# A change to a kernel

A Trainium2 kernel in Tile. Each change is traced through the code before it is run; then its result is given, and at the end why.

## The inputs

From the reference program:

~~~python
D_MODEL = 1024
BATCH = 1
SEQ = 512
DEPTH = 2
N_A = DEPTH // 2
N_B = DEPTH - N_A
EPS = 1e-6
D_FF = ((8 * D_MODEL + 3 * 256 - 1) // (3 * 256)) * 256
SSM_EXPAND = 2
D_INNER = SSM_EXPAND * D_MODEL
SSM_HEADDIM = 64
SSM_HEADS = D_INNER // SSM_HEADDIM
SSM_STATE = 128
SSM_GROUPS = 4
SSM_HPG = SSM_HEADS // SSM_GROUPS
CONV_W = 4
SSD_CHUNK = 256
D_XBC = D_INNER + 2 * SSM_GROUPS * SSM_STATE
D_SSM_IN = D_INNER + D_XBC + SSM_HEADS
NSA_HEADS = 16
NSA_KV_HEADS = 4
NSA_GROUP = NSA_HEADS // NSA_KV_HEADS
NSA_HEAD_DIM = 64
CMP_BLOCK = 32
CMP_STRIDE = 16
CMP_HIDDEN = 256
SEL_BLOCK = 64
N_SEL = 16
WINDOW = 512
Q_BLOCK = 128
N_BRANCH = 3
D_NSA_Q = NSA_HEADS * NSA_HEAD_DIM + NSA_HEADS * N_BRANCH
D_KV = 6 * NSA_KV_HEADS * NSA_HEAD_DIM
ROPE_THETA = 500000.0
ROT_DIMS = NSA_HEAD_DIM // 4
DEPTH_2 = 1
CHUNK = 64
GDN_HEADS = 4
GDN_HEAD_DIM = 128
GDN_WIDTH = GDN_HEADS * GDN_HEAD_DIM
GDN_CONV = 4
SB_HEADS = 8
SB_HEAD_DIM = 64
SB_WIDTH = SB_HEADS * SB_HEAD_DIM
def setup_inputs(seed=0):
    out = dict(first_inputs(seed))
    for name, value in second_inputs(seed + 1).items():
        if name != "x":
            out[name + "_2"] = value
    return out
def setup_inputs(seed=0):
    import zlib
    import numpy as np
    out = dict(_drawn_inputs(seed))
    spreads = {}
    factors = {'cmp_pos_k': 6.69,
     'norm_mix_pre_2': 4.022,
     'gdn_norm_w_2': 59.022,
     'norm_mix_post_2': 19.195,
     'norm_ffn_pre_2': 54.252,
     'norm_ffn_post_2': 103.796}
    for name, (base, spread) in spreads.items():
        noise = np.random.default_rng([zlib.crc32(name.encode()), seed]).standard_normal(out[name].shape)
        drawn = base * np.exp(spread * noise) if base else spread * noise
        out[name] = __import__('jax').numpy.asarray(drawn.astype(out[name].dtype))
    for name, factor in factors.items():
        out[name] = (out[name] * factor).astype(out[name].dtype)
    return out
~~~

## The kernel

This version passes the check below. Parts that the changes do not touch are left out, as marked.

~~~python
import math
from contextlib import ExitStack
import numpy as np
import concourse.bass as bass
import concourse.tile as tile
from concourse import mybir
F32 = mybir.dt.float32
FR = mybir.dt.float32r
I32 = mybir.dt.int32
AF = mybir.ActivationFunctionType
ALU = mybir.AluOpType
AX = mybir.AxisListType
# ... lines 13 to 27 left out
def layout(i):
# ... lines 29 to 103 left out
    for s in (1, 2, 4, 8, 16, 32):
        m = (r // s % 2 == 1) & (q // s == r // s - 1)
        gb.append(np.stack([m & (p[:, None] < 64), m & (p[:, None] >= 64)], axis=1))
        if s == 1:
            gm.append(m)
# ... lines 109 to 117 left out
class Kern:
    def __init__(self, ctx, tc, A):
        self.tc, self.nc, self.A = tc, tc.nc, A
        nc = self.nc
        P = lambda name, bufs, **k: ctx.enter_context(tc.tile_pool(name=name, bufs=bufs, **k))
        self.const = P("const", 1)
        self.s8 = P("s8", 12)
        self.rawp = P("rawp", 3)
        self.wp = P("wp", 4)
        self.t2 = P("t2", 5)
        self.sm = P("small", 4)
        self.dp = P("dp", 1, space=bass.MemoryType.DRAM)
        self.psB = P("psb", 3, space=PSUM)
# ... lines 131 to 135 left out
        self.identR = c.tile([128, 128], FR, name="identR")
        self.ones = c.tile([128, 128], F32, name="ones")
        self.maskR = c.tile([128, 128], FR, name="maskR")
# ... lines 139 to 141 left out
        nc.scalar.activation(out=self.identR, in_=self.ident, func=AF.Copy)
        m = self.t2.tile([128, 512], F32, name="mtmp", tag="t2")
        nc.sync.dma_start(out=m[:, 0:128], in_=A["k_mask"])
        nc.scalar.activation(out=self.maskR, in_=m[:, 0:128], func=AF.Copy)
# ... lines 146 to 156 left out
        nc.sync.dma_start(out=self.cs, in_=A["c"].to_broadcast([128, 1024]))
# ... lines 158 to 163 left out
    def psum(self, a, c=0, d=0):
        self.psx.close()
        self.psA, self.psC, self.psD = [
            self.psx.enter_context(self.tc.tile_pool(name=f"ps{nm}", bufs=n, space=PSUM)) if n else None
            for nm, n in (("a", a), ("c", c), ("d", d))]
    def touch(self, t):
        c = t[(slice(None),) + (0,) * (len(t.shape) - 2) + (slice(0, 1),)]
# ... lines 171 to 175 left out
    def add_job(self, gen):
        if not self.jobs:
            self.hold = 10
        self.jobs.append(gen)
# ... lines 180 to 205 left out
    def mm3(self, out, lh, ll, rh, rl, first, last):
        mm = self.nc.tensor.matmul
        mm(out, lhsT=lh, rhs=rh, start=first, stop=False)
        mm(out, lhsT=lh, rhs=rl, start=False, stop=False)
        mm(out, lhsT=ll, rhs=rh, start=False, stop=last)
    def rsqrt(self, out, ss, mult, alloc=None):
# ... lines 212 to 252 left out
    def start(self, weights):
# ... lines 254 to 261 left out
        for kt in range(8):
            k = slice(kt, kt + 1)
# ... lines 264 to 271 left out
            ps = self.psB.tile([128, 4, 128], F32, name="psT", tag="at")
# ... lines 273 to 276 left out
            nc.scalar.activation(out=v, in_=ps, func=AF.Identity, scale=G[:, k], bias=T[:, k])
            t = hT[kt // 2][:, :, :, kt % 2]
            self.split(t[:, 0], t[:, 1], v)
            if kt < len(weights):
                src, n = weights[kt]
                tiles.append((self.wload(src, 8 * n), self.psA.tile([128, 512], F32, name="p0", tag="mm")[0:n], n))
                done.append(0)
# ... lines 284 to 300 left out
    def rows(self, col, alpha=1.0):
# ... lines 302 to 306 left out
        for h in range(2):
            ps = self.psB.tile([128, 512], F32, name="psg", tag="at")
            s = slice(512 * h, 512 * h + 512)
# ... lines 310 to 342 left out
    def norm_T(self, i, sets):
        nc = self.nc
        tk = slice(128 * i, 128 * i + 128)
        for q in range(2):
            ps = self.psB.tile([128, 4, 128], F32, name="psT", tag="at")
# ... lines 348 to 351 left out
            for G, T, hT in sets:
                v = self.t2.tile([128, 4, 128], F32, name="v", tag="t2")
                for k in range(4):
# ... lines 355 to 357 left out
                    else:
                        nc.scalar.activation(out=v[:, k], in_=ps[:, k], func=AF.Identity,
                                             scale=G[:, kt:kt + 1], bias=T[:, kt:kt + 1])
# ... lines 361 to 363 left out
    def proj_T(self, hT, w, out, ncol=128, blocks=slice(0, 4), kts=range(8)):
        out = out.rearrange("p (b t) -> p b t", t=128)[:, blocks]
        for kt in kts:
            a, h = slice(kt * ncol, kt * ncol + ncol), hT[kt // 2][:, :, blocks, kt % 2]
            self.mm3(out, w[:, 0, a], w[:, 1, a], h[:, 0], h[:, 1], kt == 0, kt == 7)
    def proj_halves(self, hT, srcs):
        tiles = [(self.wload(src, 8 * n, self.nc.gpsimd),
                  self.psA.tile([128, 512], F32, name="p0", tag="mm")[0:n], n) for src, n in srcs]
        for h in range(2):
            for w, ps, n in tiles:
                self.proj_T(hT, w, ps, n, slice(2 * h, 2 * h + 2))
        return [ps for _, ps, _ in tiles]
    def out_chunk(self, gT, ws, nk, sink):
        for i in range(4):
            tk = slice(128 * i, 128 * i + 128)
            pss = []
            for h in range(2):
                ps = self.psA.tile([128, 512], F32, name="pso", tag="mm")
                for k in range(nk):
                    w, g = ws[k], gT[k // 2]
                    a = slice(h * 512, h * 512 + 512)
                    self.mm3(ps, g[:, 0, k % 2, tk], g[:, 1, k % 2, tk], w[:, 0, a], w[:, 1, a],
                             k == 0, k == nk - 1)
                pss.append(ps)
            sink(i, pss)
    def post(self, i, y, gp, alpha=1.0):
        nc = self.nc
        rs = self.neg_rstd(y, alpha * alpha / 1024, 1)
        nc.gpsimd.tensor_tensor(out=y, in0=y, in1=gp, op=ALU.mult)
        nc.vector.scalar_tensor_tensor(out=self.x[i], in0=y, scalar=rs, in1=self.x[i], op0=ALU.mult, op1=ALU.add)
    def ffn(self, l, hT, gc, after):
        nc, A = self.nc, self.A
        ysum = self.new_y()
        chunks = [(0, 2), (2, 4), (6, 4), (10, 4), (14, 4), (18, 4)]
        for ci, (t0, nk) in enumerate(chunks):
            gT = self.new_g()
            if ci == 0:
                first = self.proj_halves(hT, [(A["ffn_in"][l, k], 128) for k in range(4)])
            for k in range(nk):
                if ci == 0:
                    pa, pb = first[2 * k:2 * k + 2]
                else:
                    wa, wb = [self.wload(A["ffn_in"][l, 2 * (t0 + k) + j]) for j in range(2)]
                    pa = self.psA.tile([128, 512], F32, name="pa", tag="mm")
                    pb = self.psA.tile([128, 512], F32, name="pb", tag="mm")
                    self.proj_T(hT, wa, pa)
                    self.proj_T(hT, wb, pb)
                g = self.t2.tile([128, 512], F32, name="g", tag="t2")
                nc.scalar.activation(out=g, in_=pa, func=AF.Silu)
                nc.vector.tensor_tensor(out=g, in0=g, in1=pb, op=ALU.mult)
                self.split(gT[k // 2][:, 0, k % 2], gT[k // 2][:, 1, k % 2], g)
            ws = [self.wload(A["ffn_out"][l, t0 + j]) for j in range(nk)]
            if ci == len(chunks) - 1:
                self.flush()
                gp = self.rows(gc)
            self.out_chunk(gT, ws, nk, self.sink(ysum, ci == 0, ci == len(chunks) - 1,
                                                 lambda i: (self.post(i, ysum[i], gp), after(i))))
    def sink(self, ysum, first, last, fin, rstd=None):
        nc = self.nc
        def f(i, pss):
            for h in range(2):
                d = ysum[i][:, 512 * h:512 * h + 512]
                if rstd is not None:
                    r = rstd[:, i:i + 1]
                    if first:
                        nc.vector.tensor_scalar(out=d, in0=pss[h], scalar1=r, scalar2=None, op0=ALU.mult)
                    else:
                        nc.vector.scalar_tensor_tensor(out=d, in0=pss[h], scalar=r, in1=d,
                                                       op0=ALU.mult, op1=ALU.add)
                elif first:
                    nc.vector.tensor_copy(d, pss[h])
                else:
                    nc.vector.tensor_tensor(out=d, in0=pss[h], in1=d, op=ALU.add)
            if last:
                fin(i)
        return f
    def mamba(self, hT, first, gc, after):
        nc, A, tc = self.nc, self.A, self.tc
# ... lines 442 to 448 stand in the diff
            nc.sync.dma_start(out=cb_, in_=A["convb"])
            nc.vector.tensor_scalar(out=cw, in0=cw, scalar1=0.5, scalar2=None, op0=ALU.mult)
            nc.vector.tensor_scalar(out=cb_, in0=cb_, scalar1=0.5, scalar2=None, op0=ALU.mult)
            hp = one.tile([32, 2], F32, name="hp")
            nc.sync.dma_start(out=hp, in_=A["ssm_h"])
            ea = hp[:, 1:2]
            nc.scalar.activation(out=ea, in_=ea, func=AF.Exp)
            dcol = one.tile([128, 16], F32, name="dcol")
            ncol = one.tile([128, 16], F32, name="ncol")
            nc.sync.dma_start(out=dcol, in_=A["ssm_dc"])
            nc.sync.dma_start(out=ncol, in_=A["ssm_nc"])
            xpad = [one.tile([128, 516], F32, name=f"xpad{j}") for j in range(2)]
            for t in xpad:
                nc.vector.memset(t[:, 0:3], 0.0)
            pd = first[0]
            e, rl = [two.tile([128, 512], F32, name=nm, tag="yv")[0:32] for nm in ("sp_e", "sp_r")]
            nc.scalar.activation(out=e, in_=pd, func=AF.Abs, bias=hp[:, 0:1])
            nc.scalar.activation(out=e, in_=e, func=AF.Exp, scale=-1.0)
            nc.vector.tensor_scalar(out=rl, in0=pd, scalar1=hp[:, 0:1], scalar2=0.0, op0=ALU.add, op1=ALU.max)
            acsR = one.tile([64, 512], FR, name="acsR")
            dtok, ntok = [one.tile([128, 4, 32], F32, name=nm) for nm in ("dtok", "ntok")]
            tdt = one.tile([128, 2, 32], F32, name="tdt")
            def decays():
                T2 = lambda nm: self.t2.tile([128, 512], F32, name=nm, tag="t2")[0:32]
                dtT = T2("dtT")
                self.log1p_add(dtT, e, rl, T2)
                acs = T2("acs")
                dta = T2("dta")
                nc.vector.tensor_scalar(out=dta, in0=dtT, scalar1=ea, scalar2=-1.0, op0=ALU.mult, op1=ALU.mult)
                on = T2("on")
                nc.vector.memset(on, 1.0)
                for c in range(2):
                    s = slice(256 * c, 256 * c + 256)
                    nc.vector.tensor_tensor_scan(out=acs[:, s], data0=on[:, s], data1=dta[:, s], initial=0.0,
                                                 op0=ALU.mult, op1=ALU.add)
                nc.scalar.activation(out=acsR[0:32], in_=acs, func=AF.Copy)
                nc.vector.tensor_tensor(out=acsR[32:64], in0=acs, in1=acsR[0:32], op=ALU.subtract)
                pt = self.psB.tile([128, 512], F32, name="pt", tag="at")
                for i in range(4):
                    nc.tensor.transpose(pt[:, 32 * i:32 * i + 32], dtT[:, 128 * i:128 * i + 128], self.ident[0:32, 0:32])
                    nc.tensor.transpose(pt[:, 128 + 32 * i:160 + 32 * i], acs[:, 128 * i:128 * i + 128],
                                        self.ident[0:32, 0:32])
                atok = self.t2.tile([128, 4, 32], F32, name="atok", tag="t2")
                nc.vector.tensor_copy(dtok, pt[:, 0:128])
                nc.vector.tensor_copy(atok, pt[:, 128:256])
                nc.vector.tensor_scalar(out=ntok, in0=pt[:, 128:256], scalar1=-1.0, scalar2=None, op0=ALU.mult)
                pl = self.psB.tile([128, 512], F32, name="pl", tag="at")
                nc.tensor.matmul(pl[:, 0:32], lhsT=self.ident[:, 127:128].to_broadcast([128, 128]), rhs=atok[:, 1],
                                 start=True, stop=True)
                for i in range(2):
                    nc.vector.tensor_tensor(out=tdt[:, i], in0=pl[:, 0:32], in1=ntok[:, i], op=ALU.add)
                nc.scalar.activation(out=tdt, in_=tdt, func=AF.Exp)
                nc.vector.tensor_tensor(out=tdt, in0=tdt, in1=dtok[:, 0:2], op=ALU.mult)
            nx = [0]
            def conv(ps, f, out):
                xq = xpad[nx[0] % 2]
                nx[0] += 1
                acc = self.t2.tile([128, 512], F32, name="cacc", tag="t2")
                nc.scalar.activation(out=xq[:, 3:515], in_=ps, func=AF.Copy)
                nc.scalar.activation(out=acc, in_=ps, func=AF.Identity, scale=cw[:, f, 3:4], bias=cb_[:, f:f + 1])
                for k in (2, 1, 0):
                    nc.vector.scalar_tensor_tensor(out=acc, in0=xq[:, k:k + 512], scalar=cw[:, f, k:k + 1], in1=acc,
                                                   op0=ALU.mult, op1=ALU.add)
                th = self.t2.tile([128, 512], F32, name="cth", tag="t2")
                nc.scalar.activation(out=th, in_=acc, func=AF.Tanh)
                nc.vector.scalar_tensor_tensor(out=out, in0=th, scalar=1.0, in1=acc, op0=ALU.add, op1=ALU.mult)
            pair8 = lambda nm: [[t[:, j] for j in range(4)] for t in
                                [self.touch(self.s8.tile([128, 4, 512], F32, name=nm, tag="s8")) for _ in range(2)]]
            xz = [pair8("xz0")]
            ysum = self.new_y()
            def project(g):
                BT = gpool.tile([128, 512], F32, name="BT", tag="BT")
                CT = gpool.tile([128, 512], F32, name="CT", tag="CT")
                xs, zs = xz[g]
                for t in range(10):
                    if g == 0 and t == 4:
                        decays()
                    if g == 0 and t < 2:
                        ps = first[1 + t]
                    else:
                        w = self.wload(A["ssm_in"][10 * g + t], eng=nc.gpsimd)
                        ps = self.psA.tile([128, 512], F32, name="pp", tag="mm")
                        self.proj_T(hT, w, ps)
                    if t < 2:
                        conv(ps, 16 + 4 * t + g, (BT, CT)[t])
                    elif t < 6:
                        conv(ps, 4 * g + t - 2, xs[t - 2])
                    else:
                        th = self.t2.tile([128, 512], F32, name="cth", tag="t2")
                        nc.scalar.activation(out=th, in_=ps, func=AF.Tanh, scale=0.5)
                        nc.vector.scalar_tensor_tensor(out=zs[t - 6], in0=th, scalar=1.0, in1=ps,
                                                       op0=ALU.add, op1=ALU.mult)
                return BT, CT
            def ssd(g, BT, CT):
                xs, zs = xz[g]
                if g < 3:
                    xz.append(pair8("xz"))
                gT = [self.touch(t) for t in self.new_g()]
                xdt = one.tile([128, 4, 512], F32, name="xdt", tag="xdt")
                xtl = [two.tile([128, 512], F32, name="xtl", tag="yv") for _ in range(2)]
                btk = one.tile([128, 2, 128], F32, name="btk", tag="btk")
                hs = slice(8 * g, 8 * g + 8)
                for i in range(4):
                    ps = self.psB.tile([128, 512], F32, name="px", tag="at")
                    tk = slice(128 * i, 128 * i + 128)
                    for j in range(4):
                        nc.tensor.transpose(ps[:, 128 * j:128 * j + 128], xs[j][:, tk], self.ident)
                    p3 = ps.rearrange("p (h d) -> p h d", d=64)
                    nc.vector.tensor_tensor(
                        out=xdt[:, i].rearrange("p (h d) -> p h d", d=64), in0=p3,
                        in1=dtok[:, i, hs].unsqueeze(2).to_broadcast([128, 8, 64]), op=ALU.mult)
                    if i < 2:
                        nc.vector.tensor_tensor(
                            out=xtl[i].rearrange("p (h d) -> p h d", d=64), in0=p3,
                            in1=tdt[:, i, hs].unsqueeze(2).to_broadcast([128, 8, 64]), op=ALU.mult)
                ps = self.psB.tile([128, 512], F32, name="px", tag="at")
                for i in range(2):
                    nc.tensor.transpose(ps[:, 128 * i:128 * i + 128], BT[:, 128 * i:128 * i + 128], self.ident)
                nc.scalar.activation(out=btk, in_=ps[:, 0:256], func=AF.Copy)
                st = one.tile([128, 512], F32, name="st", tag="st")
                ps = self.psB.tile([128, 512], F32, name="px", tag="at")
                for i in range(2):
                    nc.tensor.matmul(ps, lhsT=btk[:, i], rhs=xtl[i], start=(i == 0), stop=(i == 1))
                nc.scalar.activation(out=st, in_=ps, func=AF.Copy)
                cb = one.tile([128, 2, 384], F32, name="cb", tag="cb")
                for c in range(2):
                    ps = self.psB.tile([128, 512], F32, name="px", tag="at")
                    o = 256 * c
# ... lines 577 to 626 stand in the diff
                                                   op0=ALU.mult, op1=ALU.add)
                    nc.vector.tensor_tensor(out=zs[j], in0=yv, in1=zs[j], op=ALU.mult)
                    if sqs is None:
                        sqs = one.tile([128, 512], F32, name="sqs", tag="sqs")
                        nc.scalar.activation(out=sqs, in_=zs[j], func=AF.Square)
                    else:
                        sq = two.tile([128, 512], F32, name="sq", tag="yv")
                        nc.scalar.activation(out=sq, in_=zs[j], func=AF.Square)
                        nc.vector.tensor_tensor(out=sqs, in0=sq, in1=sqs, op=ALU.add)
                    gh, gl = gT[j // 2][:, 0, j % 2], gT[j // 2][:, 1, j % 2]
                    nc.scalar.activation(out=gh, in_=zs[j], func=AF.Copy, scale=ncol[:, f:f + 1])
                    nc.vector.scalar_tensor_tensor(out=gl, in0=zs[j], scalar=ncol[:, f:f + 1],
                                                   in1=gh, op0=ALU.mult, op1=ALU.subtract)
                ps = self.psB.tile([128, 512], F32, name="px", tag="at")
                for i in range(4):
                    nc.tensor.matmul(ps[:, i:i + 1], lhsT=sqs[:, 128 * i:128 * i + 128], rhs=self.ones[:, 0:1],
                                     start=True, stop=True)
                rg = self.sm.tile([128, 4], F32, name="rg", tag="rg")
                self.rsqrt(rg, ps[:, 0:4], 0.25 / 512)
                nc.vector.tensor_scalar(out=rg, in0=rg, scalar1=0.5, scalar2=None, op0=ALU.mult)
                return gT, rg
            def output(g, gT, rg):
                ws = [self.wload(A["ssm_out"][4 * g + j]) for j in range(4)]
                gp = None
                if g == 3:
                    self.load_x()
                    self.flush()
                    gp = self.rows(gc)
                self.out_chunk(gT, ws, 4, self.sink(ysum, g == 0, g == 3,
                                                    lambda i: (self.post(i, ysum[i], gp), after(i)), rstd=rg))
            bc, todo = project(0), None
            for g in range(4):
                done = ssd(g, *bc)
                if todo is not None:
                    output(g - 1, *todo)
                todo = done
                if g < 3:
                    bc = project(g + 1)
            output(3, *todo)
    def proj_tok(self, hT, srcs, evac):
        ws = [self.wload(s, eng=self.nc.gpsimd) for s in srcs]
        for i in range(4):
            tk = slice(128 * i, 128 * i + 128)
            ps = self.psA.tile([128, 512], F32, name="ptok", tag="mm")[:, 0:256]
            for kt in range(8):
                h, w = hT[kt // 2][:, :, i, kt % 2], ws[kt // 4]
                a = slice((kt % 4) * 256, (kt % 4) * 256 + 256)
                self.mm3(ps, h[:, 0], h[:, 1], w[:, 0, a], w[:, 1, a], kt == 0, kt == 7)
            evac(i, ps)
    def spill_x(self):
        self.xd = self.dp.tile([512, 1024], F32, name="xd", tag="xd")
        for i in range(4):
            self.nc.sync.dma_start(out=self.xd[128 * i:128 * i + 128], in_=self.x[i])
    def nsa(self, hkv, query_input, gc, after):
        nc, A, tc = self.nc, self.A, self.tc
        with ExitStack() as es:
            P = lambda name, bufs: es.enter_context(tc.tile_pool(name=name, bufs=bufs))
            one, two, three, pp = P("n1", 1), P("n2", 2), P("n3", 3), P("npp", 4)
            rope = one.tile([128, 2, 4, 8], F32, name="rope")
            nc.sync.dma_start(out=rope, in_=A["k_rope"])
            cmR = one.tile([128, 4, 32], FR, name="cmR")
            tmp = self.t2.tile([128, 512], F32, name="cmt", tag="t2")
            nc.sync.dma_start(out=tmp[:, 0:128], in_=A["k_cmask"].rearrange("p a b -> p (a b)"))
            nc.scalar.activation(out=cmR, in_=tmp[:, 0:128], func=AF.Copy)
            kcT = one.tile([128, 4, 2, 32], F32, name="kcT")
            vcr = one.tile([128, 4, 64], F32, name="vcr")
            vbd = one.tile([128, 4, 64], F32, name="vbd")
            nc.gpsimd.memset(kcT, 0.0)
            nc.gpsimd.memset(vcr, 0.0)
            nc.gpsimd.memset(vbd, 0.0)
            t2xs = []
            for z in range(2):
                t2x = self.s8.tile([128, 4, 512], F32, name="kc2", tag="s8")
                t2xs.append(t2x)
                nc.vector.memset(t2x[64:128, :, 511:512], 0.0)
                for m, ps in enumerate(self.proj_halves(hkv, [(A["w_kvT"][2 * z + m], 128) for m in range(2)])):
                    for e in range(2):
                        r = slice(64 * e, 64 * e + 64)
                        nc.scalar.activation(out=t2x[0:64, 2 * m + e], in_=ps[r], func=AF.Copy)
                        nc.vector.tensor_copy(t2x[64:128, 2 * m + e, 0:511], ps[r, 1:512])
            for z, nm in enumerate("kv"):
                t2x = t2xs[z]
                pe = two.tile([128, 16], F32, name="pe", tag="pe")
# ... lines 710 to 712 left out
                ph = [self.psB.tile([128, 512], F32, name=f"ph{m}", tag="at") for m in range(2)]
# ... lines 714 to 727 left out
                pb = self.psB.tile([128, 512], F32, name="pbias", tag="at")
                for m in range(2):
                    nc.tensor.matmul(pb[:, m:m + 1], lhsT=pa[:, 128 * m:128 * m + 128], rhs=self.ones[:, 0:1],
                                     start=True, stop=True)
                bias = two.tile([128, 2], F32, name="bias", tag="bias")
                nc.vector.tensor_copy(bias, pb[:, 0:2])
                for m in range(2):
                    u = self.t2.tile([128, 124], F32, name="u", tag="t2")
                    th = self.t2.tile([128, 124], F32, name="th", tag="t2")
                    nc.vector.tensor_scalar(out=u, in0=ph[m][:, 0:124], scalar1=bias[:, m:m + 1], scalar2=0.5,
# ... lines 738 to 741 left out
                pc = self.psB.tile([128, 512], F32, name="pc", tag="at")
# ... lines 743 to 756 left out
            def rot(t):
                x1, x2 = t[:, :, :, 0:8], t[:, :, :, 8:16]
                cs, sn = [rope[:, k].unsqueeze(2).to_broadcast([128, 4, 4, 8]) for k in range(2)]
# ... lines 760 to 765 left out
            def transp(dst, src, i, pool):
                ps = pool[0].tile([128, 4, 128], FR, name="ptr", tag=pool[1])
                for h in range(4):
                    nc.tensor.transpose(ps[:, h], src[:, h], self.identR)
# ... lines 770 to 772 left out
            for b in range(2):
# ... lines 774 to 777 left out
                kT.append([self.s8.tile([128, 4, 512], FR, name=f"kT{b}{k}", tag="s8") for k in range(2)])
                for i in range(4):
                    sh, sl = [self.t2.tile([128, 4, 2, 64], FR, name=f"ks{k}", tag="t2") for k in range(2)]
                    src = kt_[:, i].unsqueeze(2).to_broadcast([128, 4, 2, 64])
# ... lines 782 to 788 left out
                V.append(v)
            w = self.wload(A["w_qg"], 384)
            pg = self.psA.tile([128, 512], F32, name="pg", tag="mm")[0:48]
# ... lines 792 to 794 left out
            ps = self.psA.tile([128, 4, 128], F32, name="pgt", tag="mm")
# ... lines 796 to 799 left out
            def cmp_p(g, qu):
                pss = self.psA.tile([128, 4, 4, 32], F32, name="psc", tag="mm")
                nc.tensor.matmul(pss, lhsT=self.identR, rhs=cmR.unsqueeze(2).to_broadcast([128, 4, 4, 32]),
# ... lines 803 to 815 left out
                nc.vector.tensor_tensor(out=pc.rearrange("p (i j) n -> p i j n", i=4)[:, :, :, 0:31],
                                        in0=pss[:, :, :, 0:31],
                                        in1=m4.unsqueeze(3).to_broadcast([128, 4, 4, 31]), op=ALU.subtract)
                nc.scalar.activation(out=p3, in_=p3, func=AF.Exp)
# ... lines 820 to 825 left out
                nc.vector.tensor_tensor(out=p3, in0=p3, in1=sc.unsqueeze(2).to_broadcast([128, 16, 31]), op=ALU.mult)
                ps = self.psA.tile([128, 512], F32, name="pct", tag="mm")
# ... lines 828 to 833 left out
            def load_q(g):
# ... lines 835 to 838 left out
                for p in range(2):
                    ps = self.psA.tile([128, 512], F32, name="pqu", tag="mm")
# ... lines 841 to 846 left out
                for i in range(4):
# ... lines 848 to 850 left out
                    transp(qs, t, i, (self.psA, "mm") if g else (self.psC, "c"))
# ... lines 852 to 855 left out
            def attend(g, pcT, qs):
# ... lines 857 to 861 left out
                def scores(u):
                    j, b, rows, mx, su, po = u[:6]
                    pr = pp.tile([128, 512], F32, name="pr", tag="pr")
                    u.append(pr)
                    for i in rows:
                        n = 128 * i + 128
                        ps = self.psB.tile([128, 512], F32, name="pss", tag="at")
                        ls = qs[:, j, 128 * i:128 * i + 128]
                        for z in range(2):
                            nc.tensor.matmul(ps[:, 0:n], lhsT=ls, rhs=kT[b][z][:, g, 0:n], start=(z == 0), stop=False)
                        nc.tensor.matmul(ps[:, 128 * i:n], lhsT=self.maskR, rhs=self.identR, start=False, stop=True)
                        nc.vector.tensor_reduce(out=mx[:, b, i:i + 1], in_=ps[:, 0:n], axis=AX.X, op=ALU.max,
                                                negate=True)
                        nc.scalar.activation(out=pr[:, PO[i]:PO[i] + n], in_=ps[:, 0:n], func=AF.Exp,
                                             bias=mx[:, b, i:i + 1], accum_out=su[:, b, i:i + 1])
                def turn(u):
# ... lines 878 to 884 left out
                    u.append(pT)
# ... lines 886 to 892 left out
                def finish(j, su, po, o):
# ... lines 894 to 896 left out
                    nc.vector.tensor_tensor(out=po, in0=po, in1=su.unsqueeze(3).to_broadcast([128, 2, 4, 64]),
# ... lines 898 to 902 left out
                    pc = self.psA.tile([128, 4, 2, 64], F32, name="pcmp", tag="mm")
# ... lines 904 to 912 left out
                def step(u=None):
                    if u is not None:
                        scores(u)
                    groups.append(u)
# ... lines 917 to 940 left out
            for g in range(4):
                oTs.append(attend(g, *qn[g]))
                for n in ((1, 2), (3,), (), ())[g]:
                    qn.append(load_q(n))
# ... lines 945 to 955 left out
    def selector(self, pool, name="sel"):
        sel = pool.tile([64, 32], FR, name=name)
        t = self.t2.tile([128, 512], F32, name="seltmp", tag="t2")
        self.nc.sync.dma_start(out=t[0:64, 0:32], in_=self.A["k_sel"])
        self.nc.scalar.activation(out=sel, in_=t[0:64, 0:32], func=AF.Copy)
        return sel
# ... lines 962 to 964 left out
    def mix2(self, hT, gc, after):
        nc, A, tc = self.nc, self.A, self.tc
        with ExitStack() as outer:
# ... lines 968 to 976 left out
            for mp in range(4):
                wb = [self.wload(A["w_br"][b, mp]) for b in range(3)]
                for z in range(2):
                    m = 2 * mp + z
                    acc = tp.tile([128, 512], F32, name="macc", tag="macc")
                    for b in range(3):
                        w = self.wload(A["gates_in"][8 * b + m])
                        pg = self.psA.tile([128, 512], F32, name="pg", tag="mm")
# ... lines 985 to 987 left out
                        pb = self.psB.tile([128, 512], F32, name="pbr", tag="at")
                        for k in range(4):
                            a = slice((4 * z + k) * 128, (4 * z + k) * 128 + 128)
                            y = ys[b][k // 2]
                            self.mm3(pb, wb[b][:, 0, a], wb[b][:, 1, a], y[:, 0, k % 2], y[:, 1, k % 2], k == 0, k == 3)
                        o = acc if b == 0 else th
                        nc.vector.scalar_tensor_tensor(out=o, in0=th, scalar=1.0, in1=pb, op0=ALU.add, op1=ALU.mult)
# ... lines 995 to 1005 left out
    def gdn_sc(self, hT):
        nc, A, tc = self.nc, self.A, self.tc
        with ExitStack() as es:
            P = lambda name, bufs: es.enter_context(tc.tile_pool(name=name, bufs=bufs))
            one, two, three = P("g1", 1), P("g2", 2), P("g3", 3)
            sel = self.selector(one)
            sel2 = one.tile([64, 4, 192], FR, name="sel2")
            nc.scalar.activation(out=sel2, in_=sel[:, 0:4].unsqueeze(2).to_broadcast([64, 4, 192]), func=AF.Copy)
# ... lines 1014 to 1031 left out
            nc.scalar.activation(out=ea, in_=ea, func=AF.Exp)
# ... lines 1033 to 1045 left out
            nc.scalar.activation(out=e, in_=pd[0:32], func=AF.Abs, bias=hp[:, 0:1])
            nc.scalar.activation(out=e, in_=e, func=AF.Exp, scale=-1.0)
# ... lines 1048 to 1055 left out
            def decays():
# ... lines 1057 to 1065 left out
                nc.scalar.activation(out=row[64:96], in_=g, func=AF.Exp)
                g3 = g.rearrange("p (c t) -> p c t", t=64)
                d3 = T2("gd").rearrange("p (c t) -> p c t", t=64)
                nc.vector.tensor_tensor(out=d3, in0=g3[:, :, 63:64].to_broadcast([32, 8, 64]), in1=g3, op=ALU.subtract)
                nc.scalar.activation(out=row[96:128], in_=d3.rearrange("p c t -> p (c t)"), func=AF.Exp)
                self.rows_hl(gR, g)
                self.rows_hl(eR, row[64:96])
                pt = self.psB.tile([128, 4, 128], F32, name="pt", tag="at")
# ... lines 1074 to 1077 left out
                pl = self.psB.tile([128, 512], F32, name="pl", tag="at")
                for h in range(4):
                    nc.tensor.matmul(pl[:, 8 * h:8 * h + 8], lhsT=sel[:, h:h + 1].to_broadcast([64, 128]),
# ... lines 1081 to 1089 left out
            def project(pr):
                H = heads[pr]
                ssq = self.psC.tile([128, 512], F32, name="ssq", tag="c")[0:32]
                for n in range(6):
# ... lines 1094 to 1099 left out
                    else:
                        w = self.wload(A["gdn_in"][t], eng=self.nc.gpsimd)
                        ps = self.psA.tile([128, 512], F32, name="pp", tag="mm")
# ... lines 1103 to 1119 left out
                for e in range(2):
                    w = self.wload(A["gdn_in"][12 + 2 * pr + e])
                    ps = self.psA.tile([128, 512], F32, name="pp", tag="mm")
# ... lines 1123 to 1132 left out
                for n in range(4):
                    ps = self.psC.tile([128, 512], F32, name="prn", tag="c")
                    nc.tensor.matmul(ps, lhsT=sel[:, n:n + 1].to_broadcast([64, 128]), rhs=rR, start=True, stop=True)
# ... lines 1136 to 1138 left out
            def short(j):
                ps = []
                for v in (0, 2, 1):
                    w = self.wload(A["sc_in"][4 * v + j])
                    p = self.psA.tile([128, 512], F32, name="psc", tag="mm")
                    self.proj_T(hT, w, p)
                    ps.append(p)
# ... lines 1146 to 1164 left out
            ya.append(y8("ya"))
            heads.append([tile8("H"), tile8("H")])
            yc.append(y8("yc"))
            H = project(0)
            for pr in range(2):
                if pr:
                    W = [tile8("W"), tile8("W")]
                    ya.append(y8("ya"))
                    yc.append(y8("yc"))
                self.gdn_pair(pr, H, W, ya[pr], one, two, three, R, sel, sel2, km, kb, kmR, col, beg, glast, gR, eR, nw)
# ... lines 1175 to 1179 left out
    def gdn_pair(self, pr, H, W, y, one, two, three, R, sel, sel2, km, kb, kmR, col, beg, glast, gR, eR, nw):
        nc = self.nc
        hs = slice(2 * pr, 2 * pr + 2)
# ... lines 1183 to 1187 left out
        par = lambda p: slice(64 * p, 64 * p + 64)
        flat = lambda t: t.rearrange("p e i c -> p (e i) c")
        bank = lambda nm: self.psB.tile([128, 2, 4, 64], F32, name=nm, tag="at")
        g4 = gR.rearrange("p (i r c) -> p i r c", i=4, r=2)
        bc = lambda v: col[:, :, v, hs].rearrange("p i e -> p e i").unsqueeze(3).to_broadcast([128, 2, 4, 64])
        dec = []
        for z in range(2):
            ps = bank("pdec")
            nc.tensor.matmul(flat(ps), lhsT=self.identR, rhs=kmR[:, z].unsqueeze(1).to_broadcast([128, 8, 64]),
# ... lines 1197 to 1201 left out
            t = two.tile([128, 2, 4, 64], F32, name=f"dec{z}", tag="dec")
            nc.vector.tensor_tensor(out=t, in0=ps, in1=bc(0), op=ALU.subtract)
            nc.scalar.activation(out=t, in_=t, func=AF.Exp, scale=1.0 - 2.0 * z)
            dec.append(t)
        for e in range(2):
            ps = self.psB.tile([128, 4, 2, 64], F32, name="pkk", tag="at")
            for i in range(4):
                for p in range(2):
                    c = slice(128 * i + 64 * p, 128 * i + 64 * p + 64)
# ... lines 1211 to 1223 left out
        idt = km[:, 0].unsqueeze(1).to_broadcast([128, 8, 64])
        for lv in range(6):
            E = []
            for e in range(2):
                E.append(three.tile([128, 4, 2, 64], F32, name="E", tag="E"))
                nc.gpsimd.tensor_tensor(out=E[e], in0=Am[:, e].unsqueeze(2).to_broadcast([128, 4, 2, 64]),
                                        in1=kb[:, lv].unsqueeze(1).to_broadcast([128, 4, 2, 64]), op=ALU.mult)
            if lv == 0:
                t = two.tile([128, 8, 64], F32, name="E0", tag="dec")
                nc.vector.tensor_tensor(out=t, in0=flat(Am), in1=km[:, 1].unsqueeze(1).to_broadcast([128, 8, 64]),
# ... lines 1234 to 1256 left out
        for e in range(2):
            h = 2 * pr + e
            for src, outs in ((2, ((vb, col[:, :, 1, h]),)), (1, ((kbg, beg[:, :, h]), (kd, col[:, :, 3, h])))):
                ps = self.psB.tile([128, 4, 128], F32, name="ptk", tag="at")
                for i in range(4):
                    nc.tensor.transpose(ps[:, i], H[e][:, src, 128 * i:128 * i + 128], self.ident)
                for o, sc in outs:
                    nc.vector.tensor_tensor(out=o[e], in0=ps, in1=sc.unsqueeze(2).to_broadcast([128, 4, 128]),
                                            op=ALU.mult)
            ps = self.psB.tile([128, 512], F32, name="peg", tag="at")
            nc.tensor.matmul(ps, lhsT=sel[:, h:h + 1].to_broadcast([64, 128]), rhs=eR, start=True, stop=True)
            nc.vector.tensor_tensor(out=H[e][:, 0], in0=H[e][:, 0], in1=ps, op=ALU.mult)
        for e in range(2):
            ps = self.psB.tile([128, 4, 128], F32, name="pw", tag="at")
# ... lines 1271 to 1273 left out
            ps = self.psB.tile([128, 4, 128], F32, name="pu", tag="at")
# ... lines 1275 to 1279 left out
        for c in range(8):
            i, p = c // 2, c % 2
            tk = slice(64 * c, 64 * c + 64)
            for e in range(2):
# ... lines 1284 to 1286 left out
                else:
                    pv = self.psB.tile([128, 128], F32, name="pv", tag="at")
                    nc.tensor.matmul(pv[par(p)], lhsT=wT[e][:, tk], rhs=S[e], start=True, stop=True)
                    vn = two.tile([128, 128], F32, name="vn", tag=f"vn{e}")[par(p)]
                    nc.vector.tensor_tensor(out=vn, in0=u[e][par(p), i], in1=pv[par(p)], op=ALU.subtract)
                if c < 7:
                    pk = self.psB.tile([128, 128], F32, name="pk", tag="at")
                    nc.tensor.matmul(pk, lhsT=kd[e][par(p), i], rhs=vn, start=True, stop=True)
                po = self.psB.tile([128, 128], F32, name="po", tag="at")
# ... lines 1296 to 1298 left out
                if c < 7:
                    Sn = two.tile([128, 128], F32, name="S", tag=f"S{e}")
# ... lines 1301 to 1314 left out
        for e in range(2):
            nc.vector.tensor_tensor(out=ot[e], in0=ot[e], in1=rs[:, e].unsqueeze(2).to_broadcast([128, 4, 128]),
                                    op=ALU.mult)
            ps = self.psB.tile([128, 4, 128], F32, name="pot", tag="at")
# ... lines 1319 to 1324 left out
    def stick(self, hT):
        nc, A, tc = self.nc, self.A, self.tc
        with ExitStack() as es:
            P = lambda name, bufs: es.enter_context(tc.tile_pool(name=name, bufs=bufs))
            one, two, three, four = P("k1", 1), P("k2", 2), P("k3", 3), P("k4", 4)
# ... lines 1330 to 1348 left out
            def load(pr):
                pq = self.psA.tile([128, 512], F32, name="pq", tag="mm")
                self.proj_T(hT, self.wload(A["sb_qk"][pr]), pq)
                pk = self.psA.tile([128, 512], F32, name="pk", tag="mm")
                self.proj_T(hT, self.wload(A["sb_qk"][4 + pr]), pk)
                ql = two.tile([128, 512], FR, name="ql", tag="ql")
                st = []
                for e in range(2):
                    r, o = slice(64 * e, 64 * e + 64), slice(64 - 64 * e, 128 - 64 * e)
# ... lines 1358 to 1365 left out
                    st.append((ks, qs, ql[r], r))
                return st
            st = load(0)
            for pr in range(4):
                po = self.psD.tile([128, 512], F32, name="po", tag="o")
                for e in range(2):
                    ks, qs, ql, r = st[e]
                    hl, att = {}, {}
                    for ui, (q0, segs) in enumerate(units):
                        n = segs[-1][1] + segs[-1][2]
                        pz = self.psB.tile([128, 512], F32, name="pz", tag="at")[:, 0:n]
                        for kt, c0, w in segs:
                            qa = max(q0, 128 * kt)
                            kc = slice(128 * kt, 128 * kt + 128)
# ... lines 1380 to 1383 left out
                        ls = four.tile([128, 512], F32, name="ls", tag="ls")[:, 0:n]
                        nc.scalar.activation(out=ls, in_=pz, func=AF.Abs)
                        nc.scalar.activation(out=ls, in_=ls, func=AF.Exp, scale=-1.0)
                        nc.scalar.activation(out=ls, in_=ls, func=AF.Ln, bias=1.0)
                        nc.vector.scalar_tensor_tensor(out=ls, in0=pz, scalar=0.0, in1=ls,
                                                       op0=ALU.min, op1=ALU.subtract)
                        lm = two.tile([128, 512], F32, name="lm", tag="lm")[:, 0:n]
                        nc.vector.tensor_tensor(out=lm, in0=ls, in1=pz, op=ALU.subtract)
# ... lines 1392 to 1402 left out
                        for kt, c0, w in segs:
# ... lines 1404 to 1406 left out
                            for k in todo:
                                t, b0, bw, qb = hl[k]
                                o = slice(c0 + qb - qa, c0 + qb - qa + bw)
                                for z in range(2):
                                    nc.tensor.matmul(pa[:, o], lhsT=upR if k == kt else onR, rhs=t[:, z, b0:b0 + bw],
                                                     start=(k == kt and z == 0),
                                                     stop=(not diag and k == todo[-1] and z == 1))
                            if diag:
                                nc.tensor.matmul(pa[:, c0:c0 + 128], lhsT=self.identR, rhs=mR, start=False, stop=True)
                        nc.vector.tensor_tensor(out=ls, in0=pa, in1=ls, op=ALU.add)
                        nc.scalar.activation(out=ls, in_=ls, func=AF.Exp)
                        att[ui] = ls
# ... lines 1419 to 1426 left out
                if pr < 3:
                    st = load(pr + 1)
                self.split(yb[pr // 2][:, 0, pr % 2], yb[pr // 2][:, 1, pr % 2], po)
            return yb
    def ffn2(self, hT, gc, after):
        nc, A = self.nc, self.A
        ysum = self.new_y()
        for c in range(8):
# ... lines 1435 to 1437 left out
            for k in range(4):
                if c == 0:
                    pa = first[k]
                else:
                    w = self.wload(A["ff1"][4 * c + k])
                    pa = self.psA.tile([128, 512], F32, name="pa", tag="mm")
# ... lines 1444 to 1465 left out
def build(tc, A, phases=(0, 1, 2)):
    with ExitStack() as ctx:
# ... lines 1468 to 1479 left out
        def boundary(sets):
            made = []
            def after(i):
                if not made:
                    for G, T, nm in sets:
                        made.append((G, T, K.new_hT(nm)))
# ... lines 1486 to 1564 left out
~~~

## The check

Each version is built for the chip and then run in the instruction-level simulator with its race detector on. The run must end, and the outputs must be finite and agree with the reference within bounds. A version can fail by a data race, a semaphore race, a deadlock, NaN or inf, wrong values, a read of memory that it has not written, or a refusal by the build. The simulator fills memory that was never written with NaN and refuses most reads of bytes that still belong to an earlier tile. Tile gives a tile its slot at its first write; tiles of one tag take their slots in the order in which the code first writes them, while other ready work may be reordered; a deadlock over slots is found when the kernel is built.

## Change 1, to the kernel above

~~~diff
--- before.py
+++ after.py
@@ -442,7 +442,10 @@
         with ExitStack() as es:
             P = lambda name, bufs: es.enter_context(tc.tile_pool(name=name, bufs=bufs))
             one, gpool, two = P("m1", 1), P("mg", 2), P("m2", 2)
+            mp = P("mm", 3)
             sel = self.selector(one)
+            tri = one.tile([128, 128], F32, name="tri")
+            nc.vector.tensor_scalar(out=tri, in0=self.maskR, scalar1=-1.0, scalar2=None, op0=ALU.is_ge)
             cw = one.tile([128, 24, 4], F32, name="cw")
             cb_ = one.tile([128, 24], F32, name="cb_")
             nc.sync.dma_start(out=cw, in_=A["convw"])
@@ -577,50 +580,51 @@
                     nc.tensor.matmul(ps[:, 0:256], lhsT=BT[:, o:o + 128], rhs=CT[:, o:o + 256], start=True, stop=True)
                     nc.tensor.matmul(ps[:, 256:384], lhsT=BT[:, o + 128:o + 256], rhs=CT[:, o + 128:o + 256],
                                      start=True, stop=True)
-                    nc.scalar.activation(out=cb[:, c], in_=ps[:, 0:384], func=AF.Copy)
+                    dg = lambda t: t.rearrange("p (b l) -> p b l", b=3)[:, 0::2]
+                    nc.vector.tensor_tensor(out=dg(cb[:, c]), in0=dg(ps[:, 0:384]),
+                                            in1=tri.unsqueeze(1).to_broadcast([128, 2, 128]), op=ALU.mult)
+                    nc.scalar.activation(out=cb[:, c, 128:256], in_=ps[:, 128:256], func=AF.Copy)
+                def decayed(j):
+                    M = []
+                    for q in range(2):
+                        h = 8 * g + 2 * j + q
+                        pb = self.psB.tile([128, 512], F32, name="pb", tag="at")
+                        nc.tensor.matmul(pb, lhsT=sel[:, h:h + 1].to_broadcast([64, 128]), rhs=acsR,
+                                         start=True, stop=True)
+                        m = mp.tile([128, 2, 384], F32, name="m", tag="m")
+                        mb = m.rearrange("p c (b l) -> p c b l", b=3)
+                        for i in range(4):
+                            nc.vector.tensor_scalar(out=mb[:, i // 2, 2 * (i % 2)], in0=pb[:, 128 * i:128 * i + 128],
+                                                    scalar1=ntok[:, i, h:h + 1], scalar2=0.0, op0=ALU.add, op1=ALU.min)
+                        for c in range(2):
+                            nc.scalar.activation(out=mb[:, c, 1], in_=pb[:, 256 * c + 128:256 * c + 256], func=AF.Exp,
+                                                 bias=ntok[:, 2 * c, h:h + 1])
+                        ce = two.tile([128, 256], F32, name="ce", tag="ce")
+                        nc.scalar.activation(out=ce, in_=pb[:, 256:512], func=AF.Exp)
+                        nc.scalar.activation(out=mb[:, :, 0::2], in_=mb[:, :, 0::2], func=AF.Exp)
+                        nc.vector.tensor_tensor(out=m, in0=m, in1=cb, op=ALU.mult)
+                        nc.vector.tensor_tensor(out=ce, in0=ce, in1=CT[:, 256:512], op=ALU.mult)
+                        M.append((m, ce))
+                    return M
                 sqs = None
+                nextM = decayed(0)
                 for j in range(4):
+                    M = nextM
+                    if j < 3:
+                        nextM = decayed(j + 1)
                     py = self.psC.tile([128, 512], F32, name="py", tag="c")
+                    vs = [slice(128 * j + 64 * q, 128 * j + 64 * q + 64) for q in range(2)]
                     for c in range(2):
                         o = 256 * c
-                        M = []
                         for q in range(2):
-                            h = 8 * g + 2 * j + q
-                            pb = self.psB.tile([128, 512], F32, name="pb", tag="at")
-                            ls = sel[:, h:h + 1].to_broadcast([64, 128])
-                            for b0, b1 in ((0, 256), (256, 384)):
-                                nc.tensor.matmul(pb[:, b0:b1], lhsT=ls, rhs=acsR[:, o + b0 // 2:o + 256],
-                                                 start=True, stop=False)
-                                nc.tensor.matmul(pb[:, b0:b0 + 128], lhsT=self.identR, rhs=self.maskR,
-                                                 start=False, stop=True)
-                            m = two.tile([128, 384], F32, name="m", tag=f"m{q}")
-                            nc.scalar.activation(out=m[:, 0:256], in_=pb[:, 0:256], func=AF.Exp,
-                                                 bias=ntok[:, 2 * c, h:h + 1])
-                            nc.scalar.activation(out=m[:, 256:384], in_=pb[:, 256:384], func=AF.Exp,
-                                                 bias=ntok[:, 2 * c + 1, h:h + 1])
-                            nc.vector.tensor_tensor(out=m, in0=m, in1=cb[:, c], op=ALU.mult)
-                            M.append(m)
-                            if c == 1:
-                                pe = self.psB.tile([128, 512], F32, name="pe", tag="at")
-                                nc.tensor.matmul(pe[:, 0:256], lhsT=ls, rhs=acsR[:, 256:512], start=True, stop=True)
-                                ce = one.tile([128, 256], F32, name="ce", tag=f"ce{q}")
-                                nc.scalar.activation(out=ce, in_=pe[:, 0:256], func=AF.Exp)
-                                nc.vector.tensor_tensor(out=ce, in0=ce, in1=CT[:, 256:512], op=ALU.mult)
-                                M.append(ce)
-                        nq = len(M) // 2
+                            nc.tensor.matmul(py[64 * q:64 * q + 64, o:o + 256], lhsT=xdt[:, 2 * c, vs[q]],
+                                             rhs=M[q][0][:, c, 0:256], start=True, stop=False)
                         for q in range(2):
-                            v = slice(128 * j + 64 * q, 128 * j + 64 * q + 64)
-                            nc.tensor.matmul(py[64 * q:64 * q + 64, o:o + 256], lhsT=xdt[:, 2 * c, v],
-                                             rhs=M[nq * q][:, 0:256], start=True, stop=False)
-                        for q in range(2):
-                            v = slice(128 * j + 64 * q, 128 * j + 64 * q + 64)
-                            nc.tensor.matmul(py[64 * q:64 * q + 64, o + 128:o + 256], lhsT=xdt[:, 2 * c + 1, v],
-                                             rhs=M[nq * q][:, 256:384], start=False, stop=(c == 0))
-                        if c == 1:
-                            for q in range(2):
-                                v = slice(128 * j + 64 * q, 128 * j + 64 * q + 64)
-                                nc.tensor.matmul(py[64 * q:64 * q + 64, o:o + 256], lhsT=st[:, v],
-                                                 rhs=M[2 * q + 1], start=False, stop=True)
+                            nc.tensor.matmul(py[64 * q:64 * q + 64, o + 128:o + 256], lhsT=xdt[:, 2 * c + 1, vs[q]],
+                                             rhs=M[q][0][:, c, 256:384], start=False, stop=(c == 0))
+                    for q in range(2):
+                        nc.tensor.matmul(py[64 * q:64 * q + 64, 256:512], lhsT=st[:, vs[q]], rhs=M[q][1],
+                                         start=False, stop=True)
                     f = 4 * g + j
                     yv = two.tile([128, 512], F32, name="yv", tag="yv")
                     nc.vector.scalar_tensor_tensor(out=yv, in0=xs[j], scalar=dcol[:, f:f + 1], in1=py,
~~~

### Trace

1. The hunks, in order.
- Hunk 1: new SBUF pool `mp` ("mm", 3 slots); new tile `tri` [128,128] F32 in `one`, written on VectorE from `self.maskR` with `is_ge`.
- Hunk 2a: the copy into `cb[:, c]` becomes a VectorE multiply by `tri` on blocks 0 and 2 and a ScalarE copy of block 1; the source is `ps`, tag "at".
- Hunk 2b: new `decayed(j)`: per head one `pb` (tag "at", 512 columns), one `m` [128,2,384] (tag "m", pool `mp`), one `ce` [128,256] (tag "ce", pool `two`, 2 slots). The tags `m0`, `m1`, `ce0`, `ce1`, the tile `pe` and the mask matmuls go.
- Hunk 2c: `decayed(j + 1)` is written ahead of the `py` matmuls of trip j; these read `M[q][0][:, c, ...]` and `M[q][1]`; the `st` matmuls move after the `c` loop.

2. Is `tri` the right triangle, from a legal operand? The removed lines added the mask as `matmul(pb[:, b0:b0 + 128], lhsT=self.identR, rhs=self.maskR)`, so `maskR[p, t]` met `acs[t] - acs[p]` before the Exp. It is therefore 0 where kept and strongly negative elsewhere; the values of `k_mask` are in lines left out. `is_ge` with -1.0 gives 1 on the kept entries, in the same orientation. `maskR` is written in `__init__`. A float32r tile as VectorE input already occurs in `in1=acsR[0:32]`; for this opcode the Trainium skill does not say.

3. Is all of `cb` written? `dg` selects blocks 0 and 2, columns 0:128 and 256:384; the ScalarE copy fills 128:256. The matmuls write `ps[:, 0:256]` and `ps[:, 256:384]`, so every column read was written. VectorE takes one PSUM input only. VectorE and ScalarE read one bank; the Trainium skill, "PSUM — Partial Sum Buffer", counts read against read as a collision, and Tile's bank tracking serializes two engines inside one tile, which orders them.

4. Do the indices of `m` match the old values? `pb[p, t] = acs_h[t]` for t in 0:512, exactly one bank of 512 fp32.
- i=0: `mb[:, 0, 0]` from `pb[:, 0:128]`, `ntok[:, 0]`.
- i=1: `mb[:, 0, 2]` from `pb[:, 128:256]`, `ntok[:, 1]`.
- i=2: `mb[:, 1, 0]` from `pb[:, 256:384]`; i=3: `mb[:, 1, 2]` from `pb[:, 384:512]`.
- Block 1: c=0 reads 128:256 with `ntok[:, 0]`; c=1 reads 384:512 with `ntok[:, 2]`.

The old code had columns 0:256 from `acsR[:, o:o + 256]` with `ntok[:, 2 * c]` and 256:384 from `acsR[:, o + 128:o + 256]` with `ntok[:, 2 * c + 1]`. These agree, and all six blocks are written before `out=m, in0=m, in1=cb`.

5. Can an Exp overflow without the additive mask? On the diagonal blocks `op1=ALU.min` with 0.0 caps the argument, so Exp is at most 1, and `tri` inside `cb` zeroes the unwanted half: finite times zero. Block 1 has t later than p in the same chunk, and `acs` falls along the chunk since `dta` is negative. `ce` is Exp of `acs[256:512]`, not positive. No inf arises.

6. Do the PSUM accumulation flags survive? For c=0, q=0 starts on partitions 0:64 and q=1 on 64:128, separate quadrants. The second pair adds onto columns 128:256 and stops. For c=1 the start clears the bank's bits on those quadrants but leaves the finished data in 0:256, then writes 256:512. The `st` matmuls follow and add onto 256:512, where the bits are set. The sequence of `py` matmuls equals the old one and each add lands on set bits.

7. Do 3 slots of tag "m" suffice? Name the tiles m0, m1 (heads of j=0), m2, m3 (j=1). Written order: `decayed(0)` gives m0, m1; at j=0 `decayed(1)` gives m2, m3; then come the `py` matmuls of j=0, the last readers of m0 and m1. m2 takes the third slot. m3 needs m0 released, that is after `rhs=M[0][0][:, 1, 256:384]` of trip 0. A reader standing later in the code than the waiting write raises the question: does that reader need anything that m3 holds up?
- The `py` matmuls of trip 0 need `xdt`, m0, m1 and a slot of tag "c". `xdt` is complete earlier. m0 and m1 are completed by instructions of `decayed(0)`.
- m3's first write is not ready while no slot is free, so the scheduler may place other ready work ahead of it, the `py` matmuls included.
- m3's `pb` holds an "at" slot in the meantime, but `py` comes from `psC`, not `psB`.

No cycle forms at j=0.

8. Do 2 slots of tag "ce" suffice? ce0 and ce1 fill both. ce2's first write, `activation(out=ce, in_=pb[:, 256:512], func=AF.Exp)`, needs ce0 released by `rhs=M[q][1]` of trip 0. That matmul needs `st`, ce0 and the earlier `py` matmuls, none from `decayed(1)`. While ce2 is held up, its `pb` stays live, and so does the `pb` of head 3: 2 of the 3 "at" slots. The `pb` of head 4 may take the third. Heads 0 and 1 allocated theirs first, by tag order, and release them once m0, m1, ce0, ce1 are written, which have free slots. Trip 0 therefore ends and frees m0, m1, ce0, ce1.

9. Middle and last trips. At j=1 the matmuls need m2, m3, ce2, ce3. By tag order m3 receives a slot before m4, and ce2, ce3 before ce4, so later tiles cannot take them first. The `pb` tiles of heads 2 and 3 already hold their banks. `py` of trip 1 needs a "c" slot; the size of `psC` is set in lines left out. With even one slot, `py` of trip 0 is released by `scalar_tensor_tensor(out=yv, ... in1=py`, which needs a "yv" slot. Those were held by `xtl`, freed by the `st` matmul, and later by `yv` and `sq`, untouched by `decayed`. At j=3 nothing is prefetched; m6, m7, ce6, ce7 drain, and the `rg` bank is allocated after `pb` of head 7.

10. Across groups: m0 of group g+1 follows m7 of group g, whose readers depend on nothing in g+1. `cb`, `st` and `xdt` have one slot each and their readers all lie in group g. The removed block held no explicit waits; Tile derives them from the accesses.

11. Space, per partition. Removed: `m0`, `m1` at 2 × 2 × 1536 = 6144 B; `ce0`, `ce1` at 2048 B. Added: `mp` 3 × 3072 = 9216 B, "ce" 2 × 1024 = 2048 B, `tri` 512 B. Net growth is 3584 B. The total cannot be formed, because several tile sizes are in lines left out.

12. Weighing. Values, coverage and PSUM flags close on printed lines. The riskiest new access is the first write of m3 and ce2, which must await readers written later in the code; it closes on `py = self.psC.tile(...)` and the trip-0 matmuls, which draw on neither tag's new tiles nor on "at". The residual risks are a build-time deadlock if the ordering proves stricter than traced, then the 3584 B of SBUF. The version is expected to pass.

Verdict before the run: it passes the check (chance of passing: 66 in 100).

### Result

The version passed the check.

## Why change 1 passed

A near version produced NaN or inf:

~~~text
NonfiniteError: dt.float32@pb_982_set:[[512, 128], [1, 256]]_acted has 741 nonfinite elements, 2.2613525390625%
~~~

From that version to this one:

~~~diff
--- before.py
+++ after.py
@@ -593,11 +593,15 @@
                                          start=True, stop=True)
                         m = mp.tile([128, 2, 384], F32, name="m", tag="m")
+                        mb = m.rearrange("p c (b l) -> p c b l", b=3)
+                        for i in range(4):
+                            nc.vector.tensor_scalar(out=mb[:, i // 2, 2 * (i % 2)], in0=pb[:, 128 * i:128 * i + 128],
+                                                    scalar1=ntok[:, i, h:h + 1], scalar2=0.0, op0=ALU.add, op1=ALU.min)
                         for c in range(2):
-                            for s0, w in ((0, 256), (256, 128)):
-                                nc.scalar.activation(out=m[:, c, s0:s0 + w], in_=pb[:, 256 * c + 256 - w:256 * c + 256],
-                                                     func=AF.Exp, bias=ntok[:, 2 * c + s0 // 256, h:h + 1])
+                            nc.scalar.activation(out=mb[:, c, 1], in_=pb[:, 256 * c + 128:256 * c + 256], func=AF.Exp,
+                                                 bias=ntok[:, 2 * c, h:h + 1])
                         ce = two.tile([128, 256], F32, name="ce", tag="ce")
                         nc.scalar.activation(out=ce, in_=pb[:, 256:512], func=AF.Exp)
-                        nc.vector.scalar_tensor_tensor(out=m, in0=m, scalar=1.0, in1=cb, op0=ALU.min, op1=ALU.mult)
+                        nc.scalar.activation(out=mb[:, :, 0::2], in_=mb[:, :, 0::2], func=AF.Exp)
+                        nc.vector.tensor_tensor(out=m, in0=m, in1=cb, op=ALU.mult)
                         nc.vector.tensor_tensor(out=ce, in0=ce, in1=CT[:, 256:512], op=ALU.mult)
                         M.append((m, ce))
~~~

The change drops the additive mask `lhsT=self.identR, rhs=self.maskR` that kept the Exp argument non-positive on the diagonal blocks. There `pb[p, t] + ntok` is `acs[t] - acs[p]`; `dta` is negative, so `acs` falls along a chunk and the difference is positive for t before p. The line that keeps it right is `op0=ALU.add, op1=ALU.min` with `scalar2=0.0`, applied to blocks 0 and 2 before `activation(out=mb[:, :, 0::2], ..., func=AF.Exp)`. Exp then stays at most 1, and `tri`, folded into `cb`, zeroes the unwanted half. Block 1 has every t after p and needs no cap.

The near version ran Exp straight from `pb` and capped afterwards with `scalar=1.0, op0=ALU.min`. The message names `pb_982_set:[[512, 128], [1, 256]]_acted`: 741 of 128 × 256 = 32768 elements, 2.26%. That is the `(0, 256)` activation, whose first 128 columns are a diagonal block: the only other 256-wide Exp from `pb`, into `ce`, has a non-positive argument.

The deciding rule comes from the message and the check: an activation result must be finite when produced, whatever a later instruction does with it. The kernel before change 1 had no such Exp exposed, since the mask went in first. On a chip the later min might have turned +inf into 1; not run.

The trace in hindsight. The forecast was right. Step 5 decided it: the cap by `ALU.min` with 0.0 ahead of Exp, and the sign argument for block 1 and `ce`. Step 2 inferred the values of `k_mask` from the removed matmul, step 9 lacked the size of `psC`, and step 11 could not form the SBUF total; all three rested on left-out lines. The result settles, for the build and the simulator, the float32r input to `is_ge`, the slot waits of m3 and ce2, and the 3584 B of growth. Step 12 ranked the slot waits as the riskiest point, while the near version broke at the Exp of step 5.

To carry over. When an additive mask ahead of an Exp is replaced by a multiplicative mask after it, check the sign of the Exp argument on the masked entries and that the cap is applied before the Exp, since a non-finite intermediate result already fails the check.
